# A change to a kernel

A Trainium2 kernel in raw Bass. Each change is traced through the code before it is run; then its result is given, and at the end why.

## The inputs

From the reference program:

~~~python
D_MODEL = 1024
BATCH = 1
SEQ = 1024
DEPTH = 1
DEC_BATCH = 8
DEC_SEQ = 1
PAST_LEN = 2048
PAGE_SIZE = 128
HEAD_DIM = 64
A_HEADS = 8
KV_HEADS = 2
GROUP = A_HEADS // KV_HEADS
CMP_STRIDE = 16
CMP_LEN = 2 * CMP_STRIDE
SEL_BLOCK = 64
N_SELECT = 16
WINDOW = 512
Q_BLOCK = 128
ATTN_SCALE = HEAD_DIM ** -0.5
B_HEADS = 8
B_DK = 128
B_DV = 64
HGRN_CHUNK = 32
D_FF = 4 * D_MODEL
DEEPNORM_ALPHA = (2.0 * DEPTH) ** 0.25
DEEPNORM_BETA = (8.0 * DEPTH) ** -0.25
LN_EPS = 1e-5
NEG = -1e30
FORCE = 1e6
Q_A = A_HEADS * HEAD_DIM
KV_A = 2 * KV_HEADS * HEAD_DIM
GATE_A = 3 * A_HEADS
Q_B = B_HEADS * B_DK
F_B = B_HEADS * B_DK
I_B = B_HEADS * B_DV
G_B = B_HEADS * B_DV
MERGE = 2 * D_MODEL
SPLITS = (Q_A, KV_A, KV_A, KV_A, GATE_A, Q_B, F_B, I_B, G_B, MERGE)
D_IN = Q_A + 3 * KV_A + GATE_A + Q_B + F_B + I_B + G_B + MERGE
kernel_name = 'nsa_hgrn2_deepnorm_hybrid_step'
~~~

The reference program's inputs, by name, type and shape:

~~~text
x_prompt: float32 [1, 1024, 1024]
x_sample: float32 [8, 1, 1024]
cache_cmp_kv: float32 [1, 160, 128, 2, 2, 64]
cache_sel_kv: float32 [1, 160, 128, 2, 2, 64]
cache_win_kv: float32 [1, 8, 512, 2, 2, 64]
state_hgrn: float32 [1, 8, 8, 128, 64]
page_table: int32 [8, 16]
w_in: float32 [1, 1024, 6424]
cmp_w: float32 [1, 2, 32, 64, 64]
cmp_pos: float32 [1, 2, 32, 64]
hgrn_lb_logits: float32 [2, 1024]
hgrn_norm_g: float32 [1, 64]
w_br_a: float32 [1, 512, 1024]
w_br_b: float32 [1, 512, 1024]
w_out: float32 [1, 1024, 1024]
ln1_g: float32 [1, 1024]
ln1_b: float32 [1, 1024]
w_up: float32 [1, 1024, 4096]
w_down: float32 [1, 4096, 1024]
ln2_g: float32 [1, 1024]
ln2_b: float32 [1, 1024]
~~~

## The kernel

This version passes the check below. Parts that the changes do not touch are left out, as marked.

~~~python
from contextlib import ExitStack
import numpy as np
import concourse.bass as bass
from concourse import mybir
F32 = mybir.dt.float32
F32R = mybir.dt.float32r
BF16 = mybir.dt.bfloat16
I32 = mybir.dt.int32
U32 = mybir.dt.uint32
ALU = mybir.AluOpType
ACT = mybir.ActivationFunctionType
AX = mybir.AxisListType
P = 128
D = 1024
KD = D // P
SEQ = 1024
NQ = SEQ // P
NB = 8
T = SEQ + NB
HD = 64
# ... lines 21 to 23 left out
STRIDE = 16
NCMP_P = SEQ // STRIDE
NCMP_S = PAST // STRIDE
CMP_LEN = 32
WINDOW = 512
# ... lines 29 to 32 left out
DV = 64
CH = 32
# ... lines 35 to 40 left out
NROW = NB * 8
# ... lines 42 to 60 left out
    row = np.arange(NROW)
# ... lines 62 to 73 left out
    at, out = 0, []
# ... lines 75 to 79 left out
def positions():
    end = STRIDE * np.arange(NCMP_P) + CMP_LEN - 1
    return np.concatenate([np.arange(SEQ), end, end]).astype(np.float32)[None, :]
RANK_C, RANK_J = 8, 5
RANK_TABLE = {}
def block_order():
    p, row = np.arange(P), np.arange(NROW)
# ... lines 87 to 98 left out
    at, out = 0, []
# ... lines 100 to 105 left out
def decode_biases():
    slope = 2.0 ** -(np.arange(NROW) % 8 + 1.0)
    l, c = np.arange(STRIDE), np.arange(NCMP_S)
    sel = slope[:, None, None] * (STRIDE * c[None, None, :] + l[None, :, None] - PAST)
    wpos = PAST - WINDOW + 4 * np.arange(P)[None, None, :] + np.arange(4)[None, :, None]
    win = np.where(PAST - wpos < WINDOW, slope[:, None, None] * (wpos - PAST), NEG)
    cmp = np.where(c < NCMP_S - 1, slope[:, None] * (STRIDE * c + CMP_LEN - 1 - PAST), NEG)
    zero = np.zeros((NROW, 1))
    return np.concatenate([sel.reshape(NROW, -1), zero, win.reshape(NROW, -1), zero, cmp], axis=1).astype(np.float32)
class Steps:
    def __init__(self, eng, sem):
        self.eng, self.sem, self.n = eng, sem, 0
    def __call__(self, ins):
        ins.then_inc(self.sem, 1)
        self.n += 1
        self.eng.wait_ge(self.sem, self.n)
def hybrid_step(nc, x_p, x_s, c_cmp, c_sel, c_win, state, table, w_in, cmp_w, cmp_pos, lb_logits, norm_g,
                w_br_a, w_br_b, w_out, ln1_g, ln1_b, w_up, w_down, ln2_g, ln2_b, consts, kpos, dbias, before_d,
                y_p, y_s_out, cmp_p, sel_p, win_p, hg_p, cmp_s, sel_s, win_s, hg_s):
    with ExitStack() as ctx:
# ... lines 126 to 132 left out
        def const(name, rows=P):
            at, n = CONSTS[name]
            return K[0:rows, at:at + n]
        ident = const("ident")
        at, n = CONSTS["cmpmask"]
# ... lines 138 to 148 left out
        WR = 4
# ... lines 150 to 154 left out
        PS = ctx.enter_context(nc.psum_tensor("PS", [P, 8, 512], F32))
        xh_kept = nc.dram_tensor("x_high_kept", [P, KD * T], F32).ap().rearrange("p (k t) -> p k t", k=KD)
        vd_kept = nc.dram_tensor("v_decode_kept", [NB, HG * DV], F32).ap()
# ... lines 158 to 161 left out
        def view(at, *dims, rows=P):
            n = int(np.prod(dims))
            assert at + n <= ARENA, (at, n)
            v = arena[0:rows, at:at + n]
            names = "abcd"[:len(dims)]
            if len(dims) > 1:
                v = v.rearrange(f"p ({' '.join(names)}) -> p {' '.join(names)}",
                                **{names[i]: dims[i] for i in range(1, len(dims))})
            return v
        o = 0
        gates = view(o, NQ + 1, 24); o += (NQ + 1) * 24
        cw2 = view(o, 2, 8, P); o += 2 * 8 * P
        cpos = view(o, 2, 16); o += 32
        cb = view(o, 2, rows=HD); o += 2
        small = view(o, 64); o += 64
        kvd = view(o, 768, rows=NB); o += 768
# ... lines 178 to 183 left out
        tabi = view(o, NB, rows=PAGES).bitcast(I32); o += NB
        tabf = view(o, NB, rows=PAGES); o += NB
        o_kept = o = (o + 7) // 8 * 8
        hA = view(o, 10, T); o += 10 * T
# ... lines 188 to 190 left out
        PT = [view(o + 1024 * i, 2, 512) for i in range(3)]; o += 3 * 1024
        o = o_x + KD * T + 2 * KD * P
        o_cw = o
        cw64 = view(o, 2, STRIDE, P)
        xs = view(o, 3, D)
        o += 2 * STRIDE * P
        o_kc = o; o += 8 * NCMP_P
        kvV = view(o, NQ, 256); o += NQ * 256
        stage = view(o, 2, 512); o += 2 * 512
        assert o + 2 * HD <= ARENA
        vcN = view(o, 2, HD)
        poscmp = arena[64:65, o:o + 2 * NCMP_P]
# ... lines 203 to 209 stand in the diff
        xhA = rounded("x_high_att", arena_at, o_x, KD, T)
        xl = rounded("x_low", xT_at, 0, KD, T)
        whA = rounded("w_high_att", arena_at, o_x + KD * T, 2, KD, P)
        wl = rounded("w_low", wring_at, 0, WR, KD, P)
        kw_at = [[o_cw + SEQ, o_k1 + SEQ], [o_kept + 9 * T, o_x + 2 * SEQ + 5 * 1024]]
        kc_at = [[o_kc + 2 * NCMP_P * (2 * low + g) for g in range(2)] for low in range(2)]
        kw = [[rounded(("k_high_window", "k_low_window")[low] + str(g), arena_at, kw_at[low][g], kc_at[low][g] + 2 * NCMP_P - kw_at[low][g])
               for g in range(2)] for low in range(2)]
        k1 = [[rounded(f"k_high_twice{g}", arena_at, (o_cw, o_k1)[g], SEQ), kw[0][g][:, 0:SEQ]] for g in range(2)]
        k2 = [[rounded(f"k_low{g}", arena_at, o_kept + (7, 6)[g] * T, SEQ) for g in range(2)], [kw[1][g][:, 0:SEQ] for g in range(2)]]
        kc1, kc2 = [[kw[low][g][:, kc_at[low][g] - kw_at[low][g]:kc_at[low][g] - kw_at[low][g] + 2 * NCMP_P] for g in range(2)]
# ... lines 221 to 226 left out
        q2 = [rounded(f"q_high{two}", arena_at, o_kept + (5 - two) * T, SEQ) for two in range(2)]
# ... lines 228 to 239 left out
        cp_ps, cp_act, cp_dve = sem("cmp_parts_ready"), sem("cmp_copied_and_k_high"), sem("cmp_steps_dve")
# ... lines 241 to 252 left out
        units = [(wv, C_QA + P * i, P, hA[:, i, :], ACT.Copy) for i in range(4, 10)]
        units += [(wv, C_GLA, 24, hG, ACT.Sigmoid)]
        units += [(wv, C_QA + P * i, P, hA[:, i, :], ACT.Copy) for i in range(4)]
# ... lines 256 to 267 left out
        def blocks(j):
# ... lines 269 to 272 left out
            return [(1, P * b, P, P * (b - lo)) for b in range(lo, i + 1)] + [(2, 0, NCMP_P, P * (i + 1 - lo))]
# ... lines 274 to 293 left out
        def pad(j):
            c0 = 512 * first_bank(j) + blocks(j)[-1][3] + NCMP_P
            return range(c0, c0 + P - NCMP_P)
# ... lines 297 to 322 left out
        o = o_kept
        raw = view(o, 2, 8 * 256); o += 2 * 8 * 256
        raww = view(o - 4096, NB, 4, P)
        raw_seventh = view(o_kept + 8 * T, 1024)
# ... lines 327 to 333 left out
        P_win = view(o, NWIN, rows=NROW); o += NWIN
        P_cmp = view(o, NCMP_S, rows=NROW); o += NCMP_S
        P_sel = view(o, NSEL, rows=NROW)
        o += NSEL
        cmpbias = view(o, NCMP_S, rows=NROW); o += NCMP_S
# ... lines 339 to 417 left out
        at, n = CONSTS["causal"][0], NB * DV
# ... lines 419 to 553 left out
        NG = F_FF // (2 * P)
        NS = NG - 2
# ... lines 556 to 591 left out
        U_M = len(units)
# ... lines 593 to 627 left out
        def unit_done(n):
            if n < U_M:
                return u_ps, 3 * (n + 1)
            if n < U_U:
                i, part = (n - U_M) // 3, (n - U_M) % 3
# ... lines 633 to 659 left out
        def _(sp):
# ... lines 661 to 778 left out
            for g in range(NG):
# ... lines 780 to 789 left out
                rows = w_down[0, 2 * P * g:2 * P * (g + 1), :]
                if g < NS:
                    sp.dma_start(wd_raw.rearrange("p (j h) n -> p j (h n)", j=2), rows.rearrange("(j p) c -> p j c", p=P)
                                 ).then_inc(wd_in[g % 2], 16)
                else:
                    sp.dma_start(wdn[:, g % 2], rows.rearrange("(j p) c -> p j c", p=P)).then_inc(wd_in[g % 2], 16)
# ... lines 796 to 804 left out
            for half in range(2):
                sp.wait_ge(y_s, len(SHARED) + half + 1)
                cols = slice(512 * half, 512 * (half + 1))
# ... lines 808 to 824 left out
        def split_high(act, n, dst):
            m = units[n][2]
            act.wait_ge(w_in_s[n % WR], 32 * (n // WR + 1))
            act.activation(dst[:, :, 0:m], wring[:, n % WR, :, 0:m], ACT.Copy).then_inc(wh_act, 1)
        def split_low(dve, n, q, high):
            m = units[n][2]
            dve.wait_ge(wh_act, q + 1)
            dve.tensor_tensor(wl[:, n % WR, :, 0:m], wring[:, n % WR, :, 0:m], high[:, :, 0:m].bitcast(F32), ALU.subtract
                              ).then_inc(wl_dve, 1)
        def unit_matmuls(pe, n):
# ... lines 835 to 850 left out
            for ci, (c0, cn) in enumerate(CHUNKS):
# ... lines 852 to 854 left out
                if n < NU_ATT:
                    mm = split_product(pe, unit_out(x, m, cn), [whA[:, n % 2, k, 0:m] for k in range(KD)],
# ... lines 857 to 866 left out
        def _(pe):
            pe.wait_ge(c_in, 16)
            def turn_x(t):
                n = toks(t)
                pe.wait_ge(x_in[t % 3], 16 * (t // 3 + 1))
                for half in range(2):
                    if t >= 2:
                        pe.wait_ge(xt_dve, 2 * (t - 2) + half + 1)
                    for j in range(4):
                        k = 4 * half + j
                        mm = pe.transpose(PS[:, 4 + 2 * (t % 2) + half, P * j:P * j + n], xs[0:n, t % 3, P * k:P * (k + 1)],
                                          ident[0:n, 0:n])
                    mm.then_inc(xt_ps, 1)
            def first_unit(ci, half):
                c0, cn = CHUNKS[ci]
                tiles = range(4 * half, 4 * half + 4)
                mm = split_product(pe, unit_out(ci, P, cn), [whA[:, 0, k, :] for k in tiles], [wl[:, 0, k, :] for k in tiles],
# ... lines 884 to 895 left out
            turn_x(6)
            pe.wait_ge(xt_dve, 2 * 6)
            first_unit(1, 0)
            turn_x(7)
            turn_x(8)
            first_unit(1, 1)
            pe.wait_ge(xt_dve, 2 * (NQ + 1))
            first_unit(2, 0)
            first_unit(2, 1)
            def page_rows():
                pe.wait_ge(tab_dve, 1)
                pe.matmul(PS[:, 7, 0:NB], const("pagespread", PAGES), tabf, start=True, stop=True).then_inc(ix_ps, 1)
# ... lines 908 to 926 stand in the diff
                pe.wait_ge(ix_s, 2)
                for g in range(2):
                    mm = pe.transpose(PS[0:NCMP_P, 7, HD * g:HD * (g + 1)], cmpK[:, 2 + g, :], ident[0:HD, 0:HD])
                mm.then_inc(cp_ps, 1)
            def kv_turn(t):
                n = toks(t)
                if t == 0:
                    pe.wait_ge(cp_dve, 4)
                    pe.wait_ge(u_act, 3 * 7)
                if t >= 2:
                    pe.wait_ge(kt_dve, 5 * (t - 1))
                bank = 4 + 2 * (t % 2)
                for j in range(6):
                    mm = pe.transpose(PS[0:n, bank + j // 4, P * (j % 4):P * (j % 4 + 1)],
                                      hA[:, 4 + j, P * t:P * t + n], ident)
                    if j == 3:
                        mm.then_inc(kt_ps, 1)
# ... lines 944 to 955 stand in the diff
                        kv_turn(t)
            pe.wait_ge(kt_dve, 5 * NQ + 3)
            def scores(j):
                h, i, wc = job(j)
                if j % 16 == 0:
                    pe.wait_ge(q_s, 4 * (j // 16 + 1))
                    pe.wait_ge(q_row, 4 * (j // 16 + 1))
                if j % 64 == 0:
                    pe.wait_ge(ka_act, (2, 6)[h // 4])
                    pe.wait_ge(ka_dve, (4, 20)[h // 4])
                    pe.wait_ge(ka_pool, (2, 5)[h // 4])
                if j < 3:
# ... lines 968 to 970 left out
                if j == 2:
                    pe.wait_ge(cp_act, 2)
# ... lines 973 to 991 left out
                for br, g, k0, n, col in spans:
# ... lines 993 to 996 left out
                    for c, m in mine:
                        mm = pe.matmul(PS[:, first_bank(j) + c // 512, c % 512:c % 512 + P], mask("ident"), m, start=False,
                                       stop=True, skip_group_check=True)
                if joined:
                    out = PS[:, first_bank(j) + at // 512, at % 512:at % 512 + 2 * P].rearrange("p (b n) -> p b n", b=2)
                    pe.matmul(out, qa, window_and_compressed(0, g, k_last), start=True, stop=False, skip_group_check=True)
                    pe.matmul(out, qb, window_and_compressed(1, g, k_last), start=False, stop=True, skip_group_check=True)
                    pe.matmul(out[:, 0, :], mask("ident"), mask("causal"), start=False, stop=True, skip_group_check=True)
                if wc:
                    col = blocks(j)[-1][3]
                    cmp = PS[:, first_bank(j) + col // 512, col % 512:col % 512 + NCMP_P]
                    if not joined:
                        pe.matmul(cmp, qa, kc1[g][:, 0:NCMP_P], start=True, stop=False)
                        pe.matmul(cmp, qb, kc2[g][0:65, 0:NCMP_P], start=False, stop=True)
                    mm = pe.matmul(cmp, mask("ident"), mask("cmpmask", i, NCMP_P), start=False, stop=True,
                                   skip_group_check=True)
                mm.then_inc(ss_ps, 1)
            def turn(j, gi):
# ... lines 1015 to 1024 left out
                for b, (br, k0, n, col) in enumerate(groups(j)[gi]):
                    mm = pe.transpose(PS[:, 4 + turned % 2, P * b:P * (b + 1)], probs(j, col, P), ident)
                mm.then_inc(t_ps, 1)
            def pv(n):
# ... lines 1029 to 1035 left out
                for b, (br, k0, r, col) in enumerate(bl):
# ... lines 1037 to 1041 left out
                    for two in range(2):
                        c = P * ((br + 1) % 3)
                        mm = pe.matmul(PS[HD * two:HD * (two + 1), 6 + i % 2, c:c + P], v,
                                       PT[(2 * n + two) % 3][:, b // 4, P * (b % 4):P * (b % 4 + 1)],
                                       start=(wc == 0 and b == 0), stop=(br == 2 or b == len(bl) - 1 - wc),
                                       skip_group_check=True)
                mm.then_inc(pv_ps, 1)
            def turn_parts(n):
                pe.wait_ge(o_act, 2 * n + 1)
                for a in range(3):
                    mm = pe.transpose(PS[:, 6 + n % 2, P * a:P * (a + 1)], out_parts(n)[:, P * a:P * (a + 1)], ident)
                mm.then_inc(ot_ps, 1)
            def turn_sum(n):
                pe.wait_ge(os_dve, 2 * n + 2)
                pe.transpose(PS[:, 6 + n % 2, 3 * P:4 * P], out_sum(n), ident).then_inc(ot_ps, 1)
# ... lines 1057 to 1075 left out
            def window_turn(b):
# ... lines 1077 to 1080 left out
                for a in range(4):
                    mm = pe.transpose(PS[:, 4 + b % 2, P * a:P * (a + 1)], window_raw(b)[:, 256 * a:256 * a + P], ident)
# ... lines 1083 to 1125 left out
            def cmp_v_turn(b):
                pe.wait_ge(kv_d, b + 1)
                pe.transpose(PS[:, 4 + 2 * (b % 2), 256:384], vct[:, b % 2, :], ident).then_inc(vc_ps, 1)
# ... lines 1129 to 1159 left out
            for m in range(16):
# ... lines 1161 to 1174 left out
                if m in (7, 8):
                    pe.wait_ge(rank_s, 1)
                    blocked = mask16[:, :, :, :].rearrange("p c j f -> p (c j f)")[:, 0:4 * (NBLK_S - 1)]
                    for s in range(2):
                        mm = pe.matmul(PS[NROW * s:NROW * (s + 1), 2 + (m - 7), :], spread16[:, :],
                                       blocked.unsqueeze(1).to_broadcast([P, 4, P]), start=False, stop=(m == 7),
                                       skip_group_check=True)
                    mm.then_inc(rk_ps, 1)
                if m == 10:
# ... lines 1184 to 1188 left out
                    pe.transpose(PS[0:NB, 7, 0:NROW], pnew[:, 1, :], ident[0:NROW, 0:NROW]).then_inc(tw_ps, 1)
# ... lines 1190 to 1200 left out
            pe.transpose(PS[0:NB, 7, NROW:2 * NROW], pnew[:, 0, :], ident[0:NROW, 0:NROW]).then_inc(ts_ps, 1)
# ... lines 1202 to 1212 left out
            for i, step in enumerate(order):
# ... lines 1214 to 1222 left out
                for q in range(2):
                    for c in range(4):
                        w, v = decode_v(4 * q + c, step)
                        mm = pe.matmul(PS[32 * c:32 * c + 8, 5 + q, 0:P], w, v, start=(i == 0), stop=(i == 22),
                                       skip_group_check=True)
# ... lines 1228 to 1267 left out
            def state_out(h):
                pe.wait_ge(sd_pool, 3 * (h + 1))
                for b in range(NB):
                    mm = pe.matmul(decode_out(h), qz[:, h, b, :], sth[:, b, :], start=(b == 0), stop=(b == NB - 1),
                                   skip_group_check=True)
                mm.then_inc(dg_ps, 1)
            def out_inner(h, t):
# ... lines 1275 to 1277 left out
                for j in range(4):
                    rows = slice(CH * j, CH * (j + 1))
                    pe.matmul(PS[rows, 3 + wstep(h, 8) % 5, DV * t:DV * (t + 1)], atm[rows, t, :], vt[rows, t, DV * h:DV * (h + 1)],
                              start=(t == 0), stop=False, skip_group_check=True)
            def out_states(h, t):
                if t == 0:
                    pe.wait_ge(s_s, NCH * (h + 1) - 1)
                for j in range(4):
                    c = 4 * t + j
                    if c:
                        mm = pe.matmul(PS[CH * j:CH * (j + 1), 3 + wstep(h, 8) % 5, DV * t:DV * (t + 1)],
                                       qT[:, h % 2, CH * c:CH * (c + 1)], Sb[:, c - 1, :], start=False, stop=True,
                                       skip_group_check=True)
# ... lines 1291 to 1319 left out
            for h in range(HG):
# ... lines 1321 to 1337 left out
                for t in range(NQ):
                    for j in range(4):
                        rows = slice(CH * j, CH * (j + 1))
# ... lines 1341 to 1441 left out
            for p, t in enumerate(LN_ORDER):
# ... lines 1443 to 1461 left out
                elif p == 1:
# ... lines 1463 to 1466 left out
                    for k in (0, 2, 7):
                        for c in range(2 if k == 7 else 4):
                            j, half = c // 2, c % 2
                            mm = pe.matmul(PS[32 * c:32 * c + NB, 2, :], mT[:, k + j, at],
                                           wo[:, k + j, 512 * half:512 * (half + 1)], start=(k == 0 and c > 0),
                                           stop=(k == (2 if j else 7)), skip_group_check=True)
# ... lines 1473 to 1504 left out
            def down_decode(g):
                pe.wait_ge(wd_in[g % 2], 16 * (g // 2 + 1))
                pe.wait_ge(sqd_dve, 2 * (g + 1))
                for c in range(4):
                    j, half = c // 2, c % 2
                    rows = wd_raw[:, c, :] if g < NS else wdn[:, g % 2, j, 512 * half:512 * (half + 1)]
                    mm = pe.matmul(PS[32 * c:32 * c + NB, 4, :], ud[:, g % 2, j, :], rows,
                                   start=(g == 0), stop=(g == NG - 1), skip_group_check=True)
                mm.then_inc(dd_ps, 1)
            def down(g, p):
                pe.wait_ge(ul_dve, MIXED + 4 * g + p + 1)
                for m, (a, b, first) in enumerate(PRODUCTS):
# ... lines 1517 to 1521 left out
                    for i, (h, w) in enumerate(((hp_high[p][:, a - 1, :], wp_high[:, b, :]), (hp_high[p][:, a - 1, :], part_low(b)),
                                                (hp_low[p][:, a, :], wp_high[:, b, :]))):
                        mm = pe.matmul(PS[:, 5 + d % 3, :], h, w, start=(first and i == 0), stop=(i == 2), skip_group_check=True)
                    mm.then_inc(dn_ps, 1)
            def down_last():
                for e, (t, gs) in enumerate(LAST):
                    tk = slice(P * t, P * t + P)
# ... lines 1529 to 1531 left out
                    for half in range(2):
                        d, cols = last_sum(e, half), slice(512 * half, 512 * (half + 1))
# ... lines 1534 to 1549 left out
        def _(act):
            for t in range(NQ + 1):
                n = toks(t)
                if t == 3:
                    split_high(act, 0, whA[:, 0])
                for half in range(2):
                    act.wait_ge(xt_ps, 2 * t + half + 1)
                    act.activation(xhA[:, 4 * half:4 * half + 4, P * t:P * t + n],
                                   PS[:, 4 + 2 * (t % 2) + half, :].rearrange("p (j n) -> p j n", j=4)[:, :, 0:n], ACT.Copy
                                   ).then_inc(xt_act, 1)
            split_high(act, 1, whA[:, 1])
# ... lines 1561 to 1566 left out
            def stage_q(n, parts=range(4)):
                cols = slice(512 * (n % 2), 512 * (n % 2 + 1))
                for p in parts:
                    two = p // 2
                    if n >= 2 and p == 0:
                        act.wait_ge(ss_ps, 16 * (n - 1))
                    q = hA[HD * two:HD * (two + 1), n // 2, cols]
                    dst = q2[two][0:HD, cols] if p % 2 else q1[two][HD * two:HD * (two + 1), cols]
                    act.activation(dst, q, ACT.Copy, scale=HD ** -0.5).then_inc(q_s, 1)
            def stage_k(g, br, cols):
                act.activation(k1[g][br][0:HD, cols], hA[HD * g:HD * (g + 1), 6 + 2 * br, cols], ACT.Copy
                               ).then_inc(ka_act, 1)
            for n in range(NU_ATT):
                if 1 <= n < NU_ATT - 1:
                    act.wait_ge(u_ps, 3 * n)
                    split_high(act, n + 1, whA[:, (n + 1) % 2])
# ... lines 1583 to 1594 stand in the diff
                    ins.then_inc(cp_act, 1)
                if n == 6:
                    act.wait_ge(cp_ps, 2)
                    act.wait_ge(u_act, 3 * 5)
                    for br in range(2):
                        stage_k(0, br, slice(0, SEQ))
                if n == 9:
                    act.wait_ge(kc_dve, 2)
                    act.wait_ge(cp_ps, 3)
                if n == NU_ATT - 1:
                    act.wait_ge(kt_ps, 2 * (NQ + 1))
                    stage_q(0)
                    stage_q(1)
                    act.activation(small[:, 63:64], ident[:, 0:1], ACT.Exp)
                    act.wait_ge(ka_pool, 3)
                unit_copy(n)
            def exp(j):
# ... lines 1612 to 1624 left out
                else:
                    n = P * min(i + 1, 5)
                    for w, (c0, cn) in enumerate(((0, n), (n, NCMP_P))):
                        act.activation(probs(j, c0, cn), sc[:, c0:c0 + cn], ACT.Exp, bias=small[:, 16 * (j % 4) + w:16 * (j % 4) + w + 1],
                                       accum_out=sums(j // 4)[:, 4 * (1 - w) + two:4 * (1 - w) + two + 1]).then_inc(e_act, 1)
            def parts(n):
# ... lines 1631 to 1634 left out
                act.activation(out_parts(n), PS[:, 6 + n % 2, 0:3 * P], ACT.Copy).then_inc(o_act, 1)
            def out(n):
                pair, i = n // NQ, n % NQ
                act.wait_ge(ot_ps, 2 * n + 2)
                act.activation(aT[:, pair, P * i:P * (i + 1)], PS[:, 6 + i % 2, 3 * P:4 * P], ACT.Copy).then_inc(o_act, 1)
# ... lines 1640 to 1642 left out
            for j in range(NJ):
# ... lines 1644 to 1649 left out
                act.activation(PT[j % 3][:, 0, 0:n], PS[:, 4 + first_group[j] % 2, 0:n], ACT.Copy).then_inc(t_act, 1)
# ... lines 1651 to 1654 left out
                if j in K_HIGH_JOBS:
                    p = K_HIGH_JOBS.index(j)
                    stage_k(1, p // 2, slice(512 * (p % 2), 512 * (p % 2 + 1)))
# ... lines 1658 to 1661 left out
            def part1(b):
# ... lines 1663 to 1665 left out
                act.activation(tmp1, PS[HD:P, 4 + 2 * (b % 2):6 + 2 * (b % 2), 0:256].rearrange(
                    "p c (g n) -> p c g n", g=2), ACT.Copy).then_inc(kv_a, 1)
            for b in range(NB):
# ... lines 1669 to 1671 left out
                act.activation(ktd[:, b % 2, :], PS[:, 4 + b % 2, :], ACT.Copy).then_inc(d_act, 1)
                if b == 1:
                    out(NOUT - 1)
            for n in range(16):
# ... lines 1676 to 1678 left out
                for s in range(2):
# ... lines 1680 to 1682 left out
                    for g in range(2):
                        act.activation(xt_of(n, 0, s, g), PS[HD * g:HD * (g + 1), s, :].rearrange("p (q n) -> p q n", q=4),
                                       ACT.Copy).then_inc(cx_act, 1)
# ... lines 1686 to 1688 left out
            for m in range(16):
# ... lines 1690 to 1693 left out
                act.activation(ksel[m % 2][:, 0, :], PS[:, 4, :], ACT.Copy).then_inc(d_act, 1)
                if m in BOTH_ACT:
                    act.wait_ge(d_ps, D_SEL + 2 * m + 2)
                    act.activation(ksel[m % 2][:, 1, :], PS[:, 5, :], ACT.Copy).then_inc(d_act, 1)
# ... lines 1698 to 1705 left out
            act.activation(ptdv[:, 8:16, :], PS[:, 4, :].rearrange("p (a n) -> p a n", a=8), ACT.Copy).then_inc(ts_act, 1)
# ... lines 1707 to 1802 left out
            def inputs_high(ci):
                for x in range(4):
                    act.activation(part_high(x, ci), part_of((aM, rT), x, ci), ACT.Copy).then_inc(wh_act, 1)
            def branch_weights_high(i):
# ... lines 1807 to 1809 left out
                for ab in range(2):
                    ins = act.activation(wbr_high[ab][:, :, :], wring[:, n % WR, 4 * ab:4 * ab + 4, :], ACT.Copy)
                ins.then_inc(wh_act, 1)
# ... lines 1813 to 1816 left out
            for s in range(3, NM):
# ... lines 1818 to 1824 left out
                if s == NM - 4:
                    act.wait_ge(wo_in[1], 16)
                    for k in range(4, 7):
                        act.activation(out_high(k), wo[:, k], ACT.Copy).then_inc(wh_act, 1)
# ... lines 1829 to 1831 left out
            def mix_high(p):
                act.activation(xl[mixed(p)], mT[mixed(p)], ACT.Copy).then_inc(uh_act, 1)
# ... lines 1834 to 1839 left out
            for k in range(4):
                act.activation(out_high(k), wo[:, k], ACT.Copy).then_inc(wh_act, 1)
            act.wait_ge(g_ps, products_done(NM - 1))
            act.activation(out_high(7), wo[:, 7], ACT.Copy).then_inc(wh_act, 1)
# ... lines 1844 to 1858 left out
            def x1_high(p):
                t = LN_ORDER[p]
                n = toks(t)
                for half in range(2):
                    act.wait_ge(xt1_ps, 2 * p + half + 1)
                    act.activation(x1h[:, 4 * half:4 * half + 4, P * t:P * t + n],
                                   PS[:, 4 + 2 * (p % 2) + half, :].rearrange("p (j n) -> p j n", j=4)[:, :, 0:n], ACT.Copy
# ... lines 1866 to 1876 left out
            def parts_high(g, p):
                act.wait_ge(l2_g, 4 * (4 * g + p + 1))
                act.activation(hp_high[p][:, :, :], hp_raw[p][:, 1:8, :], ACT.Copy).then_inc(uh_act, 1)
            def quarters_high(g):
# ... lines 1881 to 1883 left out
                act.activation(wp_high[:, 0:3, :], wd_raw[:, 1:4, :], ACT.Copy).then_inc(wdh_act, 1)
            def sums_high(g, two):
                act.wait_ge(y_g, 4 * g + 2 * (two + 1))
                act.activation(wp_high[:, 3 + 2 * two:5 + 2 * two, :], ws_raw[:, 2 * two:2 * two + 2, :], ACT.Copy).then_inc(wdh_act, 1)
# ... lines 1888 to 1890 left out
            def hidden_high(i):
# ... lines 1892 to 1894 left out
                act.activation(high[:, i % 2, 0:SEQ], raw[:, i % 2, 0:SEQ], ACT.Copy).then_inc(uh_act, 1)
# ... lines 1896 to 1923 left out
            act.activation(wdh[:, :, :], wdn[:, NS % 2], ACT.Copy).then_inc(wdh_act, 1)
# ... lines 1925 to 1927 left out
            for j in range(2):
                ins = act.activation(wdhL[j][:, :], wdn[:, (NG - 1) % 2, j], ACT.Copy)
            ins.then_inc(wdh_act, 1)
# ... lines 1931 to 1934 left out
            for p, t in enumerate(LN2_ORDER):
# ... lines 1936 to 1939 left out
                if p < NQ:
                    act.activation(rstd2[0:n, t, 2:3], mv2[0:n, t, 0:1], ACT.Copy, scale=-1.0).then_inc(ln_r, 1)
                    act.wait_ge(ln_r, at + 2)
                    act.wait_ge(l2_f, p + 1)
                    act.activation(rstd2[0:n, t, 2:3], rstd2[0:n, t, 2:3], ACT.Copy, scale=rstd2[0:n, t, 1:2]).then_inc(ln_r, 1)
# ... lines 1945 to 1951 left out
        def _(dve):
            for t in range(NQ + 1):
                n = toks(t)
                if t == 3:
                    split_low(dve, 0, 0, whA[:, 0])
                for half in range(2):
                    dve.wait_ge(xt_act, 2 * t + half + 1)
                    s = (slice(None), slice(4 * half, 4 * half + 4), slice(P * t, P * t + n))
                    dve.tensor_tensor(xl[s], PS[:, 4 + 2 * (t % 2) + half, :].rearrange("p (j n) -> p j n", j=4)[:, :, 0:n],
                                      xhA[s].bitcast(F32), ALU.subtract).then_inc(xt_dve, 1)
            split_low(dve, 1, 1, whA[:, 1])
            split_low(dve, 2, 2, whA[:, 0])
            dve.wait_ge(pos_in, 4 * 16)
            dve.tensor_copy(tabf, tabi).then_inc(tab_dve, 1)
            split_low(dve, 3, 3, whA[:, 1])
            dve.wait_ge(ix_ps, 1)
            for half in range(2):
                dve.tensor_scalar(idx[:, half, :], PS[:, 7, 0:NB], 16.0, const("half")[:, half:half + 1],
# ... lines 1970 to 1989 stand in the diff
                ins = dve.tensor_copy(kc1[g][HD:P].rearrange("p (b n) -> p b n", b=2), cmpK[:, g:g + 2, :])
            ins.then_inc(kc_dve, 1)
            dve.wait_ge(cp_act, 2)
            for g in range(2):
                ins = dve.tensor_tensor(kc2[g][0:HD].rearrange("p (b n) -> p b n", b=2), cmpK[:, g:g + 2, :],
                                        kc1[g][0:HD].rearrange("p (b n) -> p b n", b=2).bitcast(F32), ALU.subtract)
            ins.then_inc(kc_dve, 1)
            def kv_copy(t):
                n = toks(t)
                one, two = PS[0:n, 4 + 2 * (t % 2), :], PS[0:n, 5 + 2 * (t % 2), :]
                dve.wait_ge(kt_ps, 2 * t + 1)
                if t < NQ:
# ... lines 2002 to 2013 left out
            split_low(dve, 7, 7, whA[:, 1])
            for n in range(8, NU_ATT):
                split_low(dve, n, n, whA[:, n % 2])
                for t in range(3 * (n - 8), 3 * (n - 7)):
                    kv_copy(t)
            def low_k_first():
                for br in range(2):
                    k = hA[0:HD, 6 + 2 * br, 0:SEQ]
# ... lines 2022 to 2026 left out
            def low_k_second(p):
                br, cols = p // 8, slice(256 * (p // 2 % 4), 256 * (p // 2 % 4 + 1))
                k = hA[HD:P, 6 + 2 * br, cols]
# ... lines 2030 to 2035 left out
            def slope_row(n, parts=range(4)):
                cols = slice(512 * (n % 2), 512 * (n % 2 + 1))
                for p in parts:
                    two = p // 2
                    if p % 2 == 0:
                        if n >= 2 and p == 0:
                            dve.wait_ge(ss_ps, 16 * (n - 1))
                        dve.tensor_scalar(q2[two][64:65, cols], const("fresh")[64:65, cols], 0.0, 2.0 ** -(2 * (n // 2) + two + 1),
                                          ALU.mult, ALU.add).then_inc(q_row, 1)
                    else:
                        dve.wait_ge(q_s, 4 * n + 2 * two + 1)
                        at, to = slice(HD * two, HD * (two + 1)), slice(HD * (1 - two), HD * (2 - two))
                        dve.scalar_tensor_tensor(out=q1[two][to, cols], in0=hA[at, n // 2, cols], scalar=HD ** -0.5,
# ... lines 2049 to 2052 left out
            dve.memset(vcN[NCMP_P:P], 0.0)
# ... lines 2054 to 2057 left out
            def mark(ins):
                ins.then_inc(dch, 1)
                steps.n += 1
            ds = Steps(dve, dst2)
            def decode_queries(p):
# ... lines 2063 to 2065 left out
                elif p <= 8:
                    h = p - 1
                    g = h // 4
                    dve.tensor_scalar(qf[HD * g:HD * (g + 1), h:h + 72 * (NB - 1) + 1:72],
                                      hA[HD * (h % 2):HD * (h % 2 + 1), h // 2, SEQ:T], HD ** -0.5, None, ALU.mult)
                elif p == 9:
                    dve.tensor_copy(knew[:, 0, :], hA[:, 6, SEQ:T])
                elif p == 10:
                    steps(dve.tensor_copy(knew[:, 1, :], hA[:, 8, SEQ:T]))
                else:
                    steps(dve.tensor_copy(qall.rearrange("p (b h) -> p b h", b=NB), qrows))
            def maxima(j):
# ... lines 2078 to 2084 left out
                if wc:
                    c0 = blocks(j)[-1][3]
                    ins = dve.tensor_reduce(nm[:, 1:2], sc[:, c0:c0 + NCMP_P], AX.X, ALU.max, negate=True)
                    if i == 0:
                        steps(ins)
                        steps(dve.tensor_scalar(nm[:, 1:2], nm[:, 1:2], 1e29, None, ALU.min))
                    else:
                        mark(ins)
# ... lines 2093 to 2102 left out
            def scaled_sum(n):
# ... lines 2104 to 2108 left out
                dve.tensor_reduce(out_sum(n), out_parts(n).rearrange("p (br c) -> p c br", br=3), AX.X, ALU.add
# ... lines 2110 to 2141 left out
            dve.tensor_reduce(dsm[:, 16:18], pnew, AX.X, ALU.add).then_inc(nw_dve, 1)
# ... lines 2143 to 2161 left out
            def blocks_of(b):
# ... lines 2163 to 2165 left out
                for c in range(2):
                    for g in range(2):
                        dst = kcd[:, b, :] if c == 0 else vct[:, b % 2, :]
                        ins = dve.scalar_tensor_tensor(
# ... lines 2170 to 2172 left out
                ins.then_inc(kv_d, 1)
# ... lines 2174 to 2218 left out
            def rank():
                ds(dve.tensor_tensor(rk2, rk2, ranking("before").rearrange("p (j b) -> p j b", j=RANK_J), ALU.mult))
# ... lines 2221 to 2223 left out
                for c in range(RANK_C):
                    ins = dve.tensor_scalar(mask16[:, c, :, :], mask5.unsqueeze(2).to_broadcast([P, RANK_J, 4]),
                                            mine[:, c:c + 1], None, ALU.mult)
                ins.then_inc(rank_s, 1)
# ... lines 2228 to 2230 left out
            def add_scores(half):
# ... lines 2232 to 2234 left out
                for s in range(2):
                    cols = P_sel[:, 1024 * half + 512 * s:1024 * half + 512 * (s + 1)]
                    ins = dve.tensor_tensor(cols, cols, PS[NROW * s:NROW * (s + 1), 2 + half, :], ALU.add)
# ... lines 2238 to 2337 left out
            def prepare(h):
# ... lines 2339 to 2349 left out
                dve.tensor_tensor_scan(lcb, const("fresh"), lfb, 0.0, ALU.mult, ALU.add).then_inc(hs, 1)
# ... lines 2351 to 2359 left out
            def out_squares(h):
# ... lines 2361 to 2365 left out
                dve.tensor_reduce(hsm[:, 0:8], sqb, AX.X, ALU.add).then_inc(lb_s, 1)
# ... lines 2367 to 2375 left out
            for h in range(HG):
# ... lines 2377 to 2390 left out
                for c in range(NCH):
# ... lines 2392 to 2395 left out
                    if c == 0:
                        ins = dve.tensor_copy(Sb[:, 0, :], Ub[:, 0, :])
                    else:
                        ins = dve.scalar_tensor_tensor(out=Sb[:, c, :], in0=Sb[:, c - 1, :], scalar=dec[:, c:c + 1],
                                                       in1=Ub[:, c, :], op0=ALU.mult, op1=ALU.add)
                    ins.then_inc(s_s, 1)
# ... lines 2402 to 2425 left out
            for j in range(4):
                ins = dve.scalar_tensor_tensor(out=rT[:, j, SEQ:T], in0=PS[:, 2, 480 + NB * j:480 + NB * (j + 1)],
# ... lines 2428 to 2444 left out
            def branches_whole(ci):
                dve.wait_ge(g_ps, products_done(3 * SPLIT_UNITS[-1] + 2))
                for x in range(4):
                    dve.tensor_tensor(part_of((aM, rT), x, ci), part_of((am_low, rt_low), x, ci).bitcast(F32),
                                      part_high(x, ci).bitcast(F32), ALU.add).then_inc(am_whole, 1)
            def branch_weights_low(i):
                n = U_M + 3 * i + 2
                dve.wait_ge(wh_act, branch_split(i) + 1)
                for ab in range(2):
                    tiles = slice(4 * ab, 4 * ab + 4)
                    ins = dve.tensor_tensor(wl[:, n % WR, tiles, :], wring[:, n % WR, tiles, :], wbr_high[ab][:, :, :].bitcast(F32),
                                            ALU.subtract)
                ins.then_inc(wl_dve, 1)
            for s in range(NM):
# ... lines 2459 to 2480 left out
                dve.tensor_tensor(mT[:, i, c0:c0 + cn], gate_value(s, 0), gate_value(s, 1), ALU.add).then_inc(m_dve2, 1)
# ... lines 2482 to 2512 left out
            for p, t in enumerate(LN_ORDER):
# ... lines 2514 to 2518 left out
                if t < NQ:
                    dve.scalar_tensor_tensor(out=x1[:, t, :], in0=xr[:, p % 2, :], scalar=ALPHA,
                                             in1=PS[:, 2 * (p % 2):2 * (p % 2) + 2, :].rearrange("p a n -> p (a n)"),
                                             op0=ALU.mult, op1=ALU.add).then_inc(f_dve, 1)
                else:
# ... lines 2524 to 2531 left out
                    dve.tensor_tensor(y, y, PS[0:NB, 2 * (p % 2) + 1, :], ALU.add).then_inc(f_dve, 1)
# ... lines 2533 to 2595 left out
            def scale_shared(p):
                dve.wait_ge(ln_r, norm_start(p) + 5)
                lc(dve.tensor_tensor(shared_half(p), shared_half(p), lng[:, 0, 512:D], ALU.mult))
                dve.tensor_tensor(x1[:, LN2_ORDER[p], 512:D], shared_half(p), lng[:, 1, 512:D], ALU.add).then_inc(y_s, 1)
            def add_down(d, t, half, earlier):
# ... lines 2601 to 2604 left out
                dve.tensor_tensor(y, y, PS[:, 5 + d % 3, :], ALU.add).then_inc(dn_dve, 1)
            def add_product(g, p, m):
# ... lines 2607 to 2614 left out
                if m == 6:
                    y = x1[:, t, :].rearrange("p (h n) -> p h n", h=2)
                    ins = dve.tensor_tensor(y, y, sums.unsqueeze(1).to_broadcast([P, 2, 512]), ALU.add)
                else:
                    y = x1[:, t, 512 * half:512 * (half + 1)]
                    ins = dve.tensor_tensor(y, y, sums, ALU.subtract if m == 4 else ALU.add)
                ins.then_inc(dn_dve, 1)
# ... lines 2622 to 2635 left out
            def last_weights_low():
                dve.wait_ge(wdh_act, 3 * NS + 2)
                dve.wait_ge(dn_ps, product(NS, 0, 0))
                for j in range(2):
                    ins = dve.tensor_tensor(down_low(NG - 1, j), wdn[:, (NG - 1) % 2, j], wdhL[j][:, :].bitcast(F32), ALU.subtract)
                ins.then_inc(wdl_dve, 1)
# ... lines 2642 to 2723 left out
            for half in range(2):
                y = x1[:, NQ - 1, 512 * half:512 * (half + 1)]
                dve.scalar_tensor_tensor(out=y, in0=y, scalar=rstd2[:, NQ - 1, 1:2], in1=lng[:, 1, 512 * half:512 * (half + 1)],
                                         op0=ALU.mult, op1=ALU.add).then_inc(y_s, 1)
        @block.gpsimd
        def _(pool):
            def store(t):
                rows = slice(P * t, P * (t + 1))
# ... lines 2732 to 2736 left out
                if t >= NQ // 2:
                    rows = slice(P * t - WINDOW, P * (t + 1) - WINDOW)
# ... lines 2739 to 2746 left out
            for g in range(2):
                ins = pool.tensor_copy(kc2[g][64:65, :], poscmp)
            ins.then_inc(ka_pool, 1)
# ... lines 2750 to 2811 left out
            def load_state(h):
                pool.dma_start(sth, state[0, :, h].rearrange("b k v -> k b v")).then_inc(st_in, 16)
                for half in range(2):
                    rows = vd_kept[4 * half:4 * (half + 1), DV * h:DV * (h + 1)].unsqueeze(0).to_broadcast([P, 4, DV])
                    pool.dma_start(vdh[half], rows).then_inc(st_in, 16)
# ... lines 2817 to 2820 left out
            for h in range(HG):
# ... lines 2822 to 2829 left out
                for half in range(2):
                    s = sth[:, 4 * half:4 * (half + 1), :]
                    pool.tensor_tensor(s, s, vdh[half], ALU.add).then_inc(sd_pool, 1)
# ... lines 2833 to 2842 left out
            def hidden_sums(g, p):
# ... lines 2844 to 2846 left out
                pool.tensor_tensor(h[:, 4, :], h[:, 0, :], h[:, 2, :], ALU.add).then_inc(l2_g, 1)
# ... lines 2848 to 2856 left out
            for p, t in enumerate(LN2_ORDER[:NQ]):
# ... lines 2858 to 2862 left out
                pool.tensor_tensor(y, y, lng[0:toks(t), 1, cols], ALU.add).then_inc(y_g, 1)
# ... lines 2864 to 2885 left out
~~~

## The check

Each version is built for the chip and then run in the instruction-level simulator with its race detector on. The run must end, and the outputs must be finite and agree with the reference within bounds. A version can fail by a data race, a semaphore race, a deadlock, NaN or inf, wrong values, a read of memory that it has not written, or a refusal by the build. The simulator fills memory that was never written with NaN and refuses most reads of bytes that still belong to an earlier tile.

## Change 1, to the kernel above

~~~diff
--- before.py
+++ after.py
@@ -203,7 +203,7 @@
         o += 2 * HD
         hG = view(o_kept + 3 * T, T, rows=24)
         posrow = arena[64:65, o_kept + 3 * T:o_kept + 3 * T + SEQ]
-        cmpT = view(o_kept + 2 * T, 4, NCMP_P, rows=HD)
+        cmpN = view(o_kept + 2 * T, 2, P)
         cmpK = view(o_kept + 2 * T + 4 * NCMP_P, 4, NCMP_P, rows=HD)
         def probs(j, c0, n):
             return pr[:, 512 * first_bank(j) + c0:512 * first_bank(j) + c0 + n]
@@ -908,19 +908,27 @@
             def cmp_parts():
                 pe.wait_ge(cw_in, 16 * 16)
                 pe.wait_ge(u_act, 3 * 2)
+                for l in range(STRIDE):
+                    for c in range(2):
+                        for g in range(2):
+                            mm = pe.matmul(PS[NCMP_P * c:NCMP_P * (c + 1), 4 + g, 0:P],
+                                           hA[HD * g:HD * (g + 1), 4 + c, l:SEQ:STRIDE], cw64[HD * g:HD * (g + 1), c, l, :],
+                                           start=(l == 0), stop=(l == STRIDE - 1), skip_group_check=True)
+                mm.then_inc(cp_ps, 1)
+            def cmp_turn_and_bias():
+                pe.wait_ge(cp_act, 1)
                 for c in range(2):
-                    for l in range(STRIDE):
-                        for g in range(2):
-                            mm = pe.matmul(PS[:, 4 + g, c * NCMP_P:(c + 1) * NCMP_P],
-                                           cw64[HD * g:HD * (g + 1), c, l, :],
-                                           hA[HD * g:HD * (g + 1), 4 + c, l:SEQ:STRIDE],
-                                           start=(l == 0), stop=(l == STRIDE - 1))
-                mm.then_inc(cp_ps, 1)
-            def cmp_bias():
-                for c in range(2):
-                    for q in range(16):
-                        mm = pe.matmul(PS[0:HD, 6, c:c + 1], cw2[:, c, q % 8, HD * (q // 8):HD * (q // 8 + 1)],
-                                       cpos[:, c, q:q + 1], start=(q == 0), stop=(q == 15))
+                    rows = slice(NCMP_P * c, NCMP_P * (c + 1))
+                    for g in range(2):
+                        out = PS[0:HD, 4 + c, NCMP_P * g:NCMP_P * (g + 1) - 1]
+                        for part in range(2):
+                            first = NCMP_P * c + part
+                            pe.matmul(out, cmpN[rows, g, HD * part:HD * (part + 1)], ident[rows, first:first + NCMP_P - 1],
+                                      start=(part == 0), stop=(part == 1), skip_group_check=True)
+                for q in range(16):
+                    for c in range(2):
+                        mm = pe.matmul(PS[HD * c:HD * (c + 1), 6, 0:1], cw2[:, c, q % 8, HD * (q // 8):HD * (q // 8 + 1)],
+                                       cpos[:, c, q:q + 1], start=(q == 0), stop=(q == 15), skip_group_check=True)
                 mm.then_inc(cp_ps, 1)
             def cmp_value_turn():
                 pe.wait_ge(cp_dve, 3)
@@ -944,12 +952,12 @@
                 pe.transpose(PS[0:n, bank + 1, 256:280], hG[0:24, P * t:P * t + n], ident[0:24, 0:24]).then_inc(kt_ps, 1)
             for n in range(1, NU_ATT):
                 unit_matmuls(pe, n)
-                if n == 2:
+                if n == 3:
                     page_rows()
                     cmp_parts()
-                if n == 3:
-                    cmp_bias()
                 if n == 4:
+                    cmp_turn_and_bias()
+                if n == 5:
                     cmp_value_turn()
                 if 7 <= n < 10:
                     for t in range(3 * (n - 7), 3 * (n - 6)):
@@ -1583,12 +1591,10 @@
                 if n == 2:
                     act.wait_ge(pos_in, 4 * 16)
                     act.activation(masks[:, :], K[:, 0:masks.shape[1]], ACT.Copy).then_inc(mk_act, 1)
-                if n == 3:
+                if n == 4:
                     act.wait_ge(cp_ps, 1)
-                    act.activation(cmpT.rearrange("p (c g) n -> p g c n", c=2),
-                                   PS[HD:P, 4:6, 0:2 * NCMP_P].rearrange("p g (c n) -> p g c n", c=2), ACT.Copy
-                                   ).then_inc(cp_act, 1)
-                if n == 5:
+                    act.activation(cmpN, PS[:, 4:6, 0:P], ACT.Copy).then_inc(cp_act, 1)
+                if n == 6:
                     act.wait_ge(cp_dve, 3)
                     for g in range(2):
                         ins = act.activation(kc1[g][0:HD].rearrange("p (b n) -> p b n", b=2), cmpK[:, g:g + 2, :], ACT.Copy)
@@ -1970,20 +1976,20 @@
                                   ALU.mult, ALU.add).then_inc(ix_s, 1)
             for n in range(4, 6):
                 split_low(dve, n, n, whA[:, n % 2])
+            split_low(dve, 6, 6, whA[:, 0])
             cps = Steps(dve, cp_dve)
             dve.wait_ge(cp_act, 1)
             dve.wait_ge(cp_ps, 2)
-            cps(dve.tensor_copy(cb[:, 0:2], PS[0:HD, 6, 0:2]))
+            dve.tensor_copy(cb[:, 0:1], PS[0:HD, 6, 0:1])
+            cps(dve.tensor_copy(cb[:, 1:2], PS[HD:P, 6, 0:1]))
             cps(dve.memset(cmpK[:, :, :], 0.0))
             for c in range(2):
                 s = slice(2 * c, 2 * c + 2)
-                ins = dve.scalar_tensor_tensor(
-                    out=cmpK[:, s, 0:NCMP_P - 1],
-                    in0=PS[0:HD, 4:6, c * NCMP_P:(c + 1) * NCMP_P - 1],
-                    scalar=cb[0:HD, c:c + 1], in1=cmpT[:, s, 1:NCMP_P], op0=ALU.add, op1=ALU.add)
+                ins = dve.tensor_scalar(cmpK[:, s, 0:NCMP_P - 1],
+                                        PS[0:HD, 4 + c, 0:2 * NCMP_P].rearrange("p (g n) -> p g n", g=2)[:, :, 0:NCMP_P - 1],
+                                        cb[0:HD, c:c + 1], None, ALU.add)
                 if c:
                     cps(ins)
-            split_low(dve, 6, 6, whA[:, 0])
             dve.wait_ge(cp_ps, 3)
             cps(dve.tensor_copy(vcN[0:NCMP_P], PS[0:NCMP_P, 7, 0:P].rearrange("p (g e) -> p g e", g=2)))
             for g in range(2):
~~~

### Trace

**Step 1. Hunks in order.**
- Views: `cmpT` (64 rows, 4×64 columns at `o_kept + 2*T`) becomes `cmpN` (128 rows, 2×128 columns, same place). `cmpK` stays 256 columns on.
- PE `cmp_parts`: operands swapped. Output is now partitions `64c..`, banks 4+g, columns 0:128; `cp_ps` +1.
- PE `cmp_turn_and_bias` replaces `cmp_bias`: waits `cp_act` 1, writes banks 4+c rows 0:64, then bank 6 column 0 on rows `64c..`; `cp_ps` +1.
- PE call sites: `page_rows`/`cmp_parts` 2→3, bias 3→4, value turn 4→5.
- ACT: copy of banks 4:6 moves 3→4 and is full height; `kc1` copy moves 5→6.
- DVE: `split_low(6)` moves ahead of the cmp steps; `cb` comes from two copies; the sum becomes a `tensor_scalar`.

**Step 2. Does the swapped product hold the same numbers?** Stationary `hA[64g:64g+64, 4+c, l:SEQ:16]` has K=64, M=64 (l=0: tokens 0,16,..,1008; l=15: 15,..,1023). Moving `cw64[64g.., c, l, :]` has K=64, N=128. Both start at partition 64g. The output is 64×128 at partition 64c. The old result had weight column on partitions and chunk on columns; this is its transpose. After l=15, partition 64c+n, bank 4+g, column 64·part+e holds the sum for chunk n. Every byte of `PS[:, 4:6, 0:P]` is written.

**Step 3. Do the interleaved groups clear each other's bits?** First trips: (l=0,c=0,g=0) starts bank 4, quadrants 0-1; (0,0,1) bank 5, quadrants 0-1; (0,1,0) bank 4, quadrants 2-3; (0,1,1) bank 5, quadrants 2-3. The Trainium skill's PSUM page gives the zero region as the bank times the quadrants written, so the four groups are independent. Trip l=7 only accumulates; l=15 stops. Row tile g always writes bank 4+g, so no bank here sees two row tiles. The increment sits on the last matmul, and matmuls complete in program order.

**Step 4. Are the inputs ready, and are banks 4 and 5 free?** `u_act >= 6` covers units 0 and 1, that is `hA` 4 and 5. `cw_in >= 256` is kept. The last earlier use of banks 4-7 shown is `turn_x`, closed by `pe.wait_ge(xt_dve, 2 * (NQ + 1))`. The unit banks in `unit_out` are left out; the printed first units run between transposes in banks 4-7 without a bank change visible here.

**Step 5. Does `cmpN` cover live bytes in rows 64:128?** It takes 256 columns, from `2*T` to `2*T+256`, ending where `cmpK` begins. This is `hA[:, 2]`. `units` puts `hA` 4..9 at n=0..5, `hG` at 6, `hA` 0..3 at 7..10, so `hA[:, 2]` is written at n=9. There ACT first waits `kc_dve` 2 and `cp_ps` 3; the latter follows the PE reads of `cmpN`. `posrow` and `hG` begin at `3*T`, `q2` at `4*T`. Lines 221 to 226 are left out; no printed tenant shares those rows.

**Step 6. Copy and transpose.** ACT at n=4: `act.wait_ge(cp_ps, 1)`, then 128×2×128 fp32 from PSUM to SBUF, `cp_act` = 1. PE waits `cp_act` 1 before it overwrites banks 4 and 5, so both the read of `cmpN` and the bank reuse are ordered.
For c=0, part 0, `ident[0:64, 0:63]` selects k=n; part 1, `ident[0:64, 1:64]` selects k=n+1. For c=1 the slices are `ident[64:128, 64:127]` and `65:128`, inside 128 columns. Thus out[e,n] = first half of chunk n plus second half of chunk n+1, exactly the old `in0 + cmpT[.., 1:]`.
Within bank 4 the g=0 group (columns 0:63) ends before g=1 (64:127) starts; its bits being cleared costs nothing, as data stays. c=0 uses rows 0-63 and bank 4, c=1 rows 64-127 and bank 5: the row tiles are in separate banks.

**Step 7. Bias.** `PS[64c:64c+64, 6, 0:1]`, K=128, q=0 starts and q=15 stops; c alternates between quadrant pairs, so neither start touches the other group. `cw2` and `cpos` indices are those of the old loop. DVE copies `PS[0:HD, 6, 0:1]` and `PS[HD:P, 6, 0:1]` to `cb` columns 0 and 1 on rows 0:64. Only the second carries an increment; could column 0 be stale when read? The Vector page says a stale read is removed by one intervening DVE op, and there are two, with waits on both; the queue is strict FIFO.

**Step 8. The sum.** `tensor_scalar` has one PSUM tensor and an SBUF fp32 `[64,1]` scalar, so the limit of one PSUM tensor input holds. Input 64×2×63, output `cmpK[:, 2c:2c+2, 0:63]`. Columns 63 and 127, not written by the turn, are sliced away. Column 63 of `cmpK` gets the memset zero, already waited for. Order (c,g) agrees with the readers `g:g+2` and `2+g`.

**Step 9. Can the moved calls wait on each other?** Walk it:
- DVE `split_low(3)`, then waits `ix_ps` 1. PE unit 3 needs only split 3, then issues `page_rows`, `cmp_parts`.
- DVE goes on to splits 4 and 5. ACT n=3 waits `u_ps` 9 and splits high 4; n=4 waits `u_ps` 12, splits high 5, waits `cp_ps` 1 (already issued behind unit 3), copies, `cp_act` 1, then `unit_copy(4)`.
- PE unit 4 needs split 4; then the turn, `cp_ps` 2.
- DVE `split_low(6)` needs `wh_act` 7, from ACT n=5 after `u_ps` 15 (unit 4). PE gives this before blocking on anything of DVE's later work.
- DVE then takes `cp_act` 1, `cp_ps` 2 and counts `cp_dve` 1, 2, 3. PE n=5 waits `cp_dve` 3, gives `cp_ps` 3; DVE reaches 4.
- ACT n=6 waits `u_ps` 18, splits high 7, waits `cp_dve` 3, gives `cp_act` 2; DVE then passes to `split_low(7)`, which unit 7 needs.
No cycle appears. `kv_turn(0)` at n=7 waits `cp_dve` 4, which is reached and covers the reads of banks 4-7.

**Step 10. Does early `split_low(6)` overwrite a slot in use?** It writes `wl` slot 2, last used by unit 2; its wait on `wh_act` 7 follows ACT's `u_ps` 15, so units 0-4 are done. `whA[:, 0]` was unit 4's, also done.

**Step 11. `cw64` against `k1`.** `k_high_twice0` starts at `o_cw`, inside `cw64`. `stage_k(0, ...)` comes after `act.wait_ge(cp_ps, 2)` at n=6, later than all `cmp_parts` matmuls. `kc1` begins at `o_kc`, past `cw64`.

**Step 12. Weighing.** No fault was met. The riskiest new access is `cmpN` in rows 64:128 of `hA[:, 2]`, closed by `act.wait_ge(cp_ps, 3)` at n=9; next is the reuse of banks 4 and 5, closed by `pe.wait_ge(cp_act, 1)`. The remaining doubt lies in unprinted tenants and unit banks. The forecast is that the version passes.

Verdict before the run: it passes the check (chance of passing: 87 in 100).

### Result

The version passed the check. It also gave the right result on a Trainium2 chip.

## Why change 1 passed

A near version failed with a data race:

~~~text
PsumBankConflict: PSUM bank conflict (core 0): PE WRITE(PS) and the earlier PE WRITE(PS) both use PSUM bank 4, partitions 0-31, and nothing orders them: the earlier instruction is PE instruction #501 and engine PE is only synchronized with PE instructions through #425. PSUM collision: two Tensor Engine matmuls from different row tiles (stationary operands at SBUF partitions 0 and 64, tiling mode 64x64) write the same PSUM bank quadrant (partitions 0-63 and 0-63) without ordering. The PE array runs different row tiles of one tiling mode concurrently; on trn2 this is NRT error 1004 (PSUM_COLLISION) at 4 or more fp32 columns per matmul and silently wrong sums at 1-2 columns.
[cut]
~~~

From that version to this one:

~~~diff
--- before.py
+++ after.py
@@ -921,5 +921,5 @@
                     rows = slice(NCMP_P * c, NCMP_P * (c + 1))
                     for g in range(2):
-                        out = PS[0:HD, 4, NCMP_P * (2 * c + g):NCMP_P * (2 * c + g + 1) - 1]
+                        out = PS[0:HD, 4 + c, NCMP_P * g:NCMP_P * (g + 1) - 1]
                         for part in range(2):
                             first = NCMP_P * c + part
@@ -1987,5 +1987,5 @@
                 s = slice(2 * c, 2 * c + 2)
                 ins = dve.tensor_scalar(cmpK[:, s, 0:NCMP_P - 1],
-                                        PS[0:HD, 4, 0:4 * NCMP_P].rearrange("p (s n) -> p s n", s=4)[:, s, 0:NCMP_P - 1],
+                                        PS[0:HD, 4 + c, 0:2 * NCMP_P].rearrange("p (g n) -> p g n", g=2)[:, :, 0:NCMP_P - 1],
                                         cb[0:HD, c:c + 1], None, ALU.add)
                 if c:
~~~

The tightest place is the turn in `cmp_turn_and_bias`. Its stationary operand `cmpN[rows, g, ...]` starts at partition 0 for c=0 and at 64 for c=1, so the two trips use different row tiles, yet both write `PS[0:HD, ...]`, the same partitions. No wait stands between the trips. `out = PS[0:HD, 4 + c, NCMP_P * g:NCMP_P * (g + 1) - 1]` puts row tile 0 in bank 4 and row tile 64 in bank 5.

The near version wrote `PS[0:HD, 4, NCMP_P * (2 * c + g):...]`: disjoint columns, but one bank. Its message names bank 4, two PE writes, stationary operands at partitions 0 and 64 and tiling mode 64x64. The pair is likely a c=0 and a c=1 matmul of this turn, as `cmp_parts` writes bank 4 only from row tile 0. The DVE read moved to `4 + c` to match.

The deciding rule is on the PSUM page and in the message: different row tiles may not write one bank and quadrant at once, and queue order does not prevent it. `cmp_parts` keeps it by `4 + g`, with g also the row tile; `pe.wait_ge(cp_act, 1)` separates it from the turn. The near version on a chip: not run.

The trace in hindsight. Step 6 decided it: "the row tiles are in separate banks" is the line that parts this version from the near one; step 3 makes the same check for `cmp_parts`. Step 12 does not rank that access as riskiest, though it was closed.

Two statements are false. The first is in step 4: "The last earlier use of banks 4-7 shown is `turn_x`". `page_rows` writes `PS[:, 7, 0:NB]` just before `cmp_parts`. For banks 4 and 5, the ones asked about, the conclusion is unharmed. The second is in step 5: "no printed tenant shares those rows". `raw = view(o, 2, 8 * 256)` starts at `o_kept` and takes 4096 columns on all 128 rows, so it covers the columns from `2*T` to `2*T+256`, and `raww` lies over the same place; the pass shows that this overlap does no harm.

Steps 4 and 5 rested on left-out lines (`unit_out`, lines 221 to 226). The pass settles those doubts for the simulator, and the chip run gave the right result. The semaphore counts in step 9 recount correctly.

To carry over. When a change splits TensorE work by the start partition of the stationary operand, list row tile, bank and output partitions for each matmul: unordered matmuls from different row tiles of one tiling mode need separate banks or quadrants, and disjoint columns are not enough.
